# A change to a kernel

A Trainium2 kernel in raw Bass. Each change is traced through the code before it is run; then its result is given, and at the end why.

## The inputs

From the reference program:

~~~python
D_MODEL = 1024
BATCH = 1
SEQ = 512
DEPTH = 1
MEM_LEN = 256
D_MIX = D_MODEL
DN_HEAD_DIM = 128
DN_HEADS = (D_MIX // 2) // DN_HEAD_DIM
D_DN = DN_HEADS * DN_HEAD_DIM
D_RG = D_MIX - D_DN
RG_BLOCKS = 4
RG_BLOCK_W = D_RG // RG_BLOCKS
RG_C = 8.0
CONV_WIDTH = 4
CHUNK = 64
XA_HEADS = 4
XA_HEAD_DIM = D_MODEL // XA_HEADS
N_EXPERTS = 32
TOP_K = 4
D_FF = D_MODEL
SWIGLU_LIMIT = 7.0
SWIGLU_ALPHA = 1.702
MOE_BLOCK = 128
EPS = 1e-6
kernel_name = "hybrid_deltanet_rglru_memxattn_moe"
~~~

The reference program's inputs, by name, type and shape:

~~~text
x: float32 [1, 512, 1024]
mem: float32 [1, 256, 1024]
norm_mix: float32 [1, 1024]
w_in: float32 [1, 1024, 3080]
dn_conv: float32 [1, 4, 1536]
dn_a_log: float32 [1, 4]
dn_dt_bias: float32 [1, 4]
dn_norm: float32 [1, 128]
rg_conv: float32 [1, 4, 512]
rg_conv_b: float32 [1, 512]
rg_w_a: float32 [1, 4, 128, 128]
rg_b_a: float32 [1, 4, 128]
rg_w_x: float32 [1, 4, 128, 128]
rg_b_x: float32 [1, 4, 128]
rg_lambda: float32 [1, 512]
w_out: float32 [1, 1024, 1024]
norm_cross: float32 [1, 1024]
norm_mem: float32 [1, 1024]
w_cq: float32 [1, 1024, 1024]
w_ckv: float32 [1, 1024, 2048]
w_co: float32 [1, 1024, 1024]
norm_moe: float32 [1, 1024]
w_router: float32 [1, 1024, 32]
b_router: float32 [1, 32]
w_gate: float32 [1, 32, 1024, 1024]
b_gate: float32 [1, 32, 1024]
w_up: float32 [1, 32, 1024, 1024]
b_up: float32 [1, 32, 1024]
w_down: float32 [1, 32, 1024, 1024]
b_down: float32 [1, 32, 1024]
norm_final: float32 [1024]
~~~

## The kernel

This version passes the check below. Parts that the changes do not touch are left out, as marked.

~~~python
import math
from contextlib import ExitStack
import concourse.bass as bass
from concourse import mybir
ALU = mybir.AluOpType
ACT = mybir.ActivationFunctionType
AX_X = mybir.AxisListType.X
F32 = mybir.dt.float32
BF16 = mybir.dt.bfloat16
F32R = mybir.dt.float32r
I32 = mybir.dt.int32
U32 = mybir.dt.uint32
# ... lines 13 to 15 left out
def build_layer(nc, x, mem, norm_mix, w_in, dn_conv, dn_a_log, dn_dt_bias, dn_norm, rg_conv, rg_conv_b,
# ... lines 17 to 22 left out
    HALF = KT // 2
# ... lines 24 to 49 left out
    with ExitStack() as ctx:
# ... lines 51 to 54 left out
        ps = ctx.enter_context(nc.psum_tensor("ps", [P, 8, 512], F32))
        def quarters(bank):
            return ps[:, bank, :].rearrange("p (c f) -> p c f", c=4)
# ... lines 58 to 61 left out
        xs_t, hs_t = (sb(n, [P, 4, P]) for n in ("xs_t", "hs_t"))
# ... lines 63 to 68 left out
        ident = sb("ident", [P, P])
# ... lines 70 to 181 left out
        ba_done, ba_ready, g_ready, gp_done, gp_ready = sem("ba_done"), sem("ba_ready"), sem("g_ready"), sem("gp_done"), sem("gp_ready")
# ... lines 183 to 210 left out
        hst_done, HST_DONE, hst_ready, HST_READY = gp_done, 1, ba_done, 2
# ... lines 212 to 218 left out
        down_done, y_ready, rows_there = sem("down_done"), sem("y_ready"), sem("rows_there")
# ... lines 220 to 385 left out
        def _(pool):
# ... lines 387 to 392 left out
            link(pool.memset(ident[:], 0.0))
            pool.affine_select(out=ident[:], in_=ident[:], compare_op=ALU.not_equal, fill=1.0, base=0,
# ... lines 395 to 539 left out
            def block_rows_out(b):
                pool.wait_ge(y_ready, at(b, 2, 2))
# ... lines 542 to 618 left out
        def _(act):
# ... lines 620 to 638 left out
            def norm_rows(src, s, waits=()):
# ... lines 640 to 646 left out
                act.activation(xn[:, s % 2], src, ACT.Copy, scale=rstd[:, s:s + 1]).then_inc(xn_ready, 1)
            def piece_hi(f):
# ... lines 649 to 654 left out
                act.activation(parts_of(f, 0), piece(f), ACT.Copy).then_inc(wfh_ready, 1)
            def normed_hi(s, src):
                t = (s if s < NT else s - MT) % NT
                act.wait_ge(tr_evac, 2 * (s + 1))
                act.activation(act_hi[:, :, t * P:(t + 1) * P], src[:, :, t * P:(t + 1) * P], ACT.Copy).then_inc(ah_ready, 1)
# ... lines 660 to 676 left out
            def tap(j, r, nj, bias):
# ... lines 678 to 680 left out
                if bias is None:
                    act.activation(chan[:, j], ps[:, j % 6], ACT.Copy, scale=w3).then_inc(tap_ready, 1)
# ... lines 683 to 692 left out
            def sums_of(j):
                act.wait_ge(l2_done, j + 1)
                act.activation(chan[:, 16 + j], ps[:, 6 + j % 2], ACT.Copy).then_inc(l2_evac, 1)
            for j in range(24):
# ... lines 697 to 731 left out
                if j == 1:
                    act.wait_ge(bias_split, 1)
                    act.activation(b_hi, b_f, ACT.Copy).then_inc(bias_split, 1)
# ... lines 735 to 764 left out
            def rg_hi(n):
                act.wait_ge(rg_done, n + 1)
                act.activation(act_hi[:, n], chan[:, 20 + n], ACT.Copy).then_inc(ah_ready, 1)
            for h in range(H):
                act.wait_ge(x1t_done, h + 1)
                act.activation(y_m[:, h], ps[:, X1_BANK[h]], ACT.Copy).then_inc(y1_ready, 1)
            for i in range(24):
# ... lines 772 to 776 left out
                act.activation(q_m[:, i % 2], ps[:, 3 * (i % 2)], ACT.Copy).then_inc(qm_ready, 1)
                if 2 <= i < 22:
                    act.wait_ge(x1t_done, H + i - 1)
                    act.activation(x_m[:, (i - 2) % 4], ps[:, 3 * (i % 2) + 2], ACT.Copy).then_inc(x_lev, 1)
# ... lines 781 to 791 left out
            for h in range(H):
                act.wait_ge(wt_done, h + 1)
                act.activation(chan[:, 4 + h], ps[:, 6 + h % 2], ACT.Copy, scale=-1.0).then_inc(wt_ready, 1)
            for c in range(NT):
                for h in range(H):
# ... lines 797 to 799 left out
                    act.activation(vnew[:, h * P:(h + 1) * P], ps[:, h % 2, 0:P], ACT.Copy).then_inc(vn_ready, 1)
# ... lines 801 to 811 left out
            for h in range(H):
# ... lines 813 to 815 left out
                act.activation(act_hi[:, (6, 7, 4, 5)[h]], chan[:, 12 + h], ACT.Copy).then_inc(ah_ready, 1)
# ... lines 817 to 824 left out
            for m in range(MT):
                ms = slice(m * P, (m + 1) * P)
                act.wait_ge(tr_evac, 2 * (NT + m + 1))
                act.activation(mem_hi[:, :, ms], mem_t[:, :, ms], ACT.Copy).then_inc(ah_ready, 1)
# ... lines 829 to 832 left out
            def v_copy(i):
                act.wait_ge(mk_mm, 9 + i)
                act.activation(extra[:, 4 + i // 2 + 2 * (i % 2)], ps[:, i], ACT.Copy).then_inc(mk_evac, 1)
            piece_hi(F_CK)
            piece_hi(F_CK + 1)
            for i in range(KT):
                act.wait_ge(mk_mm, i + 1)
                act.activation(extra[:, 0:4, :].rearrange("p a t -> p (a t)")[:, i * M:(i + 1) * M], ps[:, i % 4, 0:M], ACT.Copy).then_inc(mk_evac, 1)
# ... lines 841 to 858 left out
            def query_copy(i):
                act.wait_ge(*used(F_CQ + i))
                act.activation(chan[:, i], ps[:, i % 2], ACT.Copy).then_inc(q_evac, 1)
# ... lines 862 to 872 left out
            def prob_copies(h):
                for m in range(MT):
                    act.wait_ge(pt_mm, 2 * h + m + 1)
                    act.activation(chan[:, 8 + 2 * h + m], ps[:, 4 + m], ACT.Copy).then_inc(pt_evac, 1)
            def value_hi(h):
                for i in (2 * h, 2 * h + 1):
                    act.wait_ge(o_mm, i + 1)
                    act.activation(act_hi[:, i], ps[:, 6 + i % 2], ACT.Copy).then_inc(ah_ready, 1)
# ... lines 881 to 915 left out
                link(act.activation(sq_scr[:, 512:D], resid[:, t, 512:D], ACT.Square, accum_out=ss[:, s:s + 1]))
                act.activation(rms[:, s:s + 1], ss[:, s:s + 1], ACT.Sqrt, scale=1.0 / D, bias=rms[:, s:s + 1]).then_inc(stat_ready, 1)
            def scaled_h2(t):
                s = 2 * NT + MT + t
                act.wait_ge(rows_ready, t + 1)
                act.wait_ge(rstd_ready, s + 1)
                act.activation(row_buf[t], row_buf[t], ACT.Copy, scale=rstd[:, s:s + 1]).then_inc(xn_ready, 1)
            def hi(c, block=None):
                m = (GM + c // KT) % 3
                k = c % KT
                if c % KT == 0:
                    slot = 2 * m
                    act.wait_ge(w_in_slot[slot], base[m] + 16 if block is None else at(block, 32, base[m] + 16))
                act.activation(split_w(c, 0), ring[:, m, k], ACT.Copy).then_inc(hi_ready, 1)
            def hi_free(c, n):
                act.wait_ge(split_used, at(n, SPLIT, c - NSPLIT + 1))
            for c in range(3, N_CO):
                if c < N_CO - 2:
                    piece_hi(F_CO + c + 2)
                if c in (8, 10):
                    norm_h2(c // 2 - 4)
                if c in (11, 13):
                    scaled_h2((c - 11) // 2)
            half_h2(2)
            half_h2(3)
            hi(0)
            hi(1)
            rest_h2(2)
            rest_h2(3)
            scaled_h2(2)
            scaled_h2(3)
            act.wait_ge(co_mm, 8)
            hi(2)
            hi(3)
            act.wait_ge(top_ready, NT + 1)
            act.activation(gates[:], gates[:], ACT.Exp).then_inc(gexp_ready, 1)
            act.wait_ge(lg_mm, NT)
            hi(4)
            hi(5)
            xt = ps[:, 6:8, :].rearrange("p b f -> p (b f)")
            for i in range(2):
                act.wait_ge(hn_out[i], 16 * (NT // 2))
            act.wait_ge(x0_mm, 1)
            act.activation(x_hi[:, 0:512], xt[:, 0:512], ACT.Copy).then_inc(x0_hi, 1)
            act.wait_ge(xgt_done, 1)
            act.activation(x_hi[:, 512:D], xt[:, 512:D], ACT.Copy).then_inc(xhi_ready, 1)
            act.wait_ge(codes_ready, 1)
            n_pairs = act.value_load(nblocks[0:1, 0:1], min_val=MIN_PAIRS, max_val=SLOTS - 1)
            def expert_hi(b):
                for c in range(NSPLIT, 13):
                    hi_free(c, b)
                    hi(c, b)
                act.wait_ge(split_used, at(b, SPLIT, KT))
                act.activation(gs, ps[:, 0:2, :].rearrange("p b f -> p (b f)"), ACT.Sigmoid, scale=1.702).then_inc(sg_ready, 1)
                for c in range(13, 22):
                    hi_free(c, b)
                    hi(c, b)
                for i in range(2):
                    act.wait_ge(hidt_done, at(b, 2, i + 1))
                    act.activation(hid_hi[:, i * 512:(i + 1) * 512], ps[:, 2 + i], ACT.Copy).then_inc(hidhi_ready, 1)
                act.wait_ge(xs_done, b[0] + (XS + 1))
                act.activation(xs_t[:], quarters(6), ACT.Copy).then_inc(xs_ready, 1)
                for c in range(22, SPLIT):
                    hi_free(c, b)
                    hi(c, b)
            def next_x_hi(b):
                act.wait_ge(xgt_done, at(b, 1, 2))
                act.activation(x_hi[:], xt, ACT.Copy).then_inc(xhi_ready, 1)
            def scaled_rows(b):
                act.wait_ge(gate_in, at(b, 16, 16))
                for i in range(2):
                    act.wait_ge(*((down_done, at(b, 1, 1)) if i == 0 else (split_used, at(b, SPLIT, SPLIT))))
                    act.activation(y_sb[:, i * 512:(i + 1) * 512], ps[:, 4 + i], ACT.Copy, scale=gate_sb[:]).then_inc(y_ready, 1)
            def next_hi(c, b):
                hi_free(SPLIT + c, b)
                if c == 0:
                    act.wait_ge(w_in_slot[2 * GM], at(b, 32, base[GM] + 48))
                act.activation(split_w(c, 0), ring[:, GM, c], ACT.Copy).then_inc(hi_ready, 1)
            def half_gate(n):
                act.wait_ge(s_used, n * 3 + (S_USED + 1))
# ... lines 996 to 1002 stand in the diff
                act.activation(y_s[:], ps[:, 4], ACT.Copy, scale=gate_s).then_inc(ys_ready, 1)
            with act.Fori(0, n_pairs) as n:
                expert_hi((n, 0))
                scaled_rows((n, 0))
                half_gate(n)
                half_hidden(n)
                next_x_hi((n, 0))
                for c in range(NSPLIT):
                    if c == NSPLIT - 1:
                        half_scaled(n)
                    next_hi(c, (n, 0))
            expert_hi((n_pairs, 0))
            scaled_rows((n_pairs, 0))
            act.wait_ge(gain_in, 16 * 4)
            act.wait_ge(split_used, at((n_pairs, 0), SPLIT, SPLIT - NSPLIT + 1))
            act.activation(bd_parts[0:3 * E], bd_rows[0:3 * E], ACT.Copy).then_inc(bias_split, 1)
            half_gate(n_pairs)
            act.wait_ge(xgt_done, n_pairs + 2)
            act.activation(g_stack, ps[0:3 * E, 6, :], ACT.Copy).then_inc(xhi_ready, 1)
            half_hidden(n_pairs)
            half_scaled(n_pairs)
            for t in range(NT):
                act.wait_ge(sum_ready, SUM + t + 1)
                if t >= 1:
                    act.wait_ge(stat_ready, 14 + t)
                link(act.activation(up, resid_end[:, t], ACT.Square, accum_out=ss[:, t:t + 1]))
                act.activation(rms[:, t:t + 1], ss[:, t:t + 1], ACT.Sqrt, scale=1.0 / D, bias=eps_t).then_inc(stat_ready, 1)
        @block.tensor
        def _(pe):
            def transposes(s, first=None):
                pe.wait_ge(xn_ready, s + 1)
                for b in range(2):
                    bank = (2 * (s % 2) + 4 if first is None else first) + b
                    if first is not None:
                        pe.wait_ge(h1_ready, 4)
                    else:
                        pe.wait_ge(tr_evac, 2 * (s - 2) + b + 1)
                    for k in range(4):
                        last = pe.transpose(quarters(bank)[:, k], xn[:, s % 2, (4 * b + k) * P:(4 * b + k + 1) * P], ident[:])
                    last.then_inc(tr_done, 1)
            def fill_wait(n, bank):
                for _ in range(n):
                    pe.matmul(ps[:, bank, 0:2 * P], sel[:, 0], sel[:, :, :].rearrange("p j f -> p (j f)"), start=True, stop=True)
            pe.wait_ge(sel_ready, 1)
            fill_wait(40, 1)
            pe.wait_ge(consts_ready, 3)
            for t in range(NT):
                pe.wait_ge(resid_in[t], 16)
                pe.wait_ge(xn_ready, t + 1)
                for b in range(2):
                    bank = 2 * (t % 2) + 4 + b
                    if t >= 2:
                        pe.wait_ge(tr_evac, 2 * (t - 2) + b + 1)
                    for k in range(4):
                        last = pe.matmul(quarters(bank)[:, k], resid[:, t, (4 * b + k) * P:(4 * b + k + 1) * P], diag[:, t], start=True, stop=True)
                    last.then_inc(tr_done, 1)
                if t == 0:
                    pe.wait_ge(par_in, 16 * 11)
                    pe.transpose(ps[:, 0, 0:P], par_rows[:], ident[:]).then_inc(par_t, 1)
            pe.wait_ge(par_ready, 1)
            pe.wait_ge(tr_evac, 2 * NT)
            pe.wait_ge(ba_in, 16)
            for k in range(KT):
                last = pe.matmul(ps[0:2 * H, 7], w_ba[:, k], chan[:, k], start=(k == 0), stop=(k == KT - 1))
            last.then_inc(ba_done, 1)
            def ba_tokens():
                pe.wait_ge(ba_ready, 1)
                for t in range(NT):
                    last = pe.transpose(ps[:, 7, 8 * t:8 * t + 8], ba_t[:, t * P:(t + 1) * P], ident[0:2 * H, 0:2 * H])
                last.then_inc(ba_done, 1)
            def by_channels(f, o, a_hi=act_hi, a_lo=act_lo):
                for k in range(KT):
                    for w, a in ((0, a_hi), (1, a_hi), (0, a_lo)):
                        last = pe.matmul(o, parts_of(f, w)[:, k], a[:, k], start=(k == 0 and w == 0 and a is a_hi),
                                         stop=(k == KT - 1 and a is a_lo))
                return last
            for j in range(24):
                pe.wait_ge(al_ready, NT)
                pe.wait_ge(wfl_ready, j + 1)
                if j >= 6:
# ... lines 1083 to 1108 left out
            def head_products(h):
                for w in range(4):
                    if h > 0:
                        pe.wait_ge(kk_evac, 4 * (h - 1) + w + 1)
                    for c in range(4):
                        kc = chan[:, 4 + h, c * P:(c + 1) * P]
                        o = quarters(4 + w)[:, c]
# ... lines 1116 to 1119 left out
                        elif w == 2:
                            last = pe.transpose(o, kc, ident[:])
                        else:
                            last = pe.transpose(o, chan[:, 8 + h, c * P:(c + 1) * P], ident[:])
                    last.then_inc(kk_done, 1)
            def first_inverse(h):
                pe.wait_ge(x1_ready, h + 1)
                for c in range(4):
                    last = pe.transpose(quarters(X1_BANK[h])[:, c], quart(x_m[:, h])[:, c], ident[:])
# ... lines 1129 to 1148 left out
            def level_q(i):
# ... lines 1150 to 1155 left out
                for c in range(4):
                    last = pe.matmul(quarters(3 * (i % 2))[:, c], quart(as_m[:, i % 2])[:, c], quart(y_m[:, h])[:, c], start=True, stop=True)
                last.then_inc(qm_done, 1)
            def level_p(i):
# ... lines 1160 to 1165 left out
                for c in range(4):
                    qc, xc = quart(q_m[:, i % 2])[:, c], quart(x_m[:, h])[:, c]
                    last = pe.matmul(quarters(3 * (i % 2) + 1)[:, c], xc, qc, start=True, stop=True)
                last.then_inc(p_done, 1)
            def level_t(i):
# ... lines 1171 to 1173 left out
                for c in range(4):
                    last = pe.transpose(quarters(3 * (i % 2) + 2)[:, c], quart(y_m[:, i % 4])[:, c], ident[:])
# ... lines 1176 to 1183 left out
            for h in range(H):
# ... lines 1185 to 1187 left out
                for c in range(4):
                    last = pe.matmul(quarters(6 + h % 2)[:, c], quart(chan[:, 4 + h])[:, c], quart(y_m[:, h])[:, c], start=True, stop=True)
# ... lines 1190 to 1192 left out
            for c in range(NT):
# ... lines 1194 to 1204 left out
                for h in range(H):
# ... lines 1206 to 1208 left out
                    o = quarters(4 + h)[:, c]
# ... lines 1210 to 1288 left out
            def prob_transposes(h):
                pe.wait_ge(p_ready, h + 1)
                pr = xn[:, h % 2].rearrange("p (t m) -> p t m", t=NT)
                for m in range(MT):
                    if h >= 1:
                        pe.wait_ge(pt_evac, 2 * (h - 1) + m + 1)
                    for t in range(NT):
                        last = pe.transpose(quarters(4 + m)[:, t], pr[:, t, m * P:(m + 1) * P], ident[:])
# ... lines 1297 to 1334 left out
            def h2_transposes(t, b, bank, count):
                pe.wait_ge(h2_ready, (2 if t < 2 else 6) + t % 2 + 1 if b == 1 else (4 if t < 2 else 5 + t % 2))
                pe.wait_ge(tr_evac, 2 * (2 * NT + MT) + count)
                for k in range(4):
                    last = pe.transpose(quarters(bank)[:, k], resid[:, t, (4 * b + k) * P:(4 * b + k + 1) * P], ident[:])
# ... lines 1340 to 1381 left out
            for b in range(2):
                for k in range(4):
                    for t in range(NT):
                        rk = row_buf[t][:, (4 * b + k) * P:(4 * b + k + 1) * P]
                        last = pe.matmul(quarters(6 + b)[:, k], rk, oh_first[:, t], start=(t == 0), stop=(t == NT - 1))
                last.then_inc(x0_mm if b == 0 else xgt_done, 1)
            def gathered_transposes(halves=(0, 1)):
                for b in halves:
                    for k in range(4):
                        last = pe.transpose(quarters(6 + b)[:, k], xg[:, (4 * b + k) * P:(4 * b + k + 1) * P], ident[:])
                if b == 1:
                    last.then_inc(xgt_done, 1)
# ... lines 1394 to 1399 left out
            pe.wait_ge(tab_step, 2)
            pe.matmul(ps[0:1, 4, 0:2 * SLOTS], extra[:, 7, 484:485], ident[:, 0:2 * SLOTS], start=True, stop=True).then_inc(tab_mm, 1)
            pe.wait_ge(codes_ready, 1)
            n_pairs = pe.value_load(nblocks[0:1, 0:1], min_val=MIN_PAIRS, max_val=SLOTS - 1)
            UP_BIAS = 4
            def bias_rows(j):
                for i in range(2):
                    last = pe.matmul(ps[:, 2 * j + i], sel[:, j], bias4[:, i * 512:(i + 1) * 512], start=True, stop=False)
                return last
            pe.wait_ge(bias4_in, 16)
            bias_rows(0)
            def expert(b):
                def tile(bank, c, i, a, last_k):
                    for part, (w, xp) in enumerate(((0, a[0]), (1, a[0]), (0, a[1]))):
                        o = pe.matmul(ps[:, bank + i], xp[:, c % KT * P:(c % KT + 1) * P], split_w(c, w)[:, i * 512:(i + 1) * 512],
                                      start=False, stop=(last_k and part == 2))
                    return o
                x_parts = (x_hi, x_lo)
                pe.wait_ge(xlo_ready, at(b, 1, 1))
                for j in range(2):
                    for k in range(KT if j == 0 else KT - 3):
                        c = KT * j + k
                        pe.wait_ge(lo_ready, at(b, SPLIT, c + 1))
                        if c == UP_BIAS:
                            bias_rows(1).then_inc(bias4_used, 1)
                        for xp, part in ((x_hi, 0), (x_hi, 1), (x_lo, 0)):
                            for i in range(2):
                                last = pe.matmul(ps[:, 2 * j + i], xp[:, k * P:(k + 1) * P], split_w(c, part)[:, i * 512:(i + 1) * 512],
                                                 start=False, stop=(k == KT - 1 and xp is x_lo))
                        last.then_inc(split_used, 1)
                for i in range(2):
                    for c in range(GU - 3, GU):
                        if i == 0:
                            pe.wait_ge(lo_ready, at(b, SPLIT, c + 1))
                        last = tile(2, c, i, x_parts, c == GU - 1)
                        if i == 1:
                            last.then_inc(split_used, 1)
                    if i == 0:
                        last.then_inc(up_half, 1)
                pe.wait_ge(xs_in, b[0] * 16 + 16)
                for k in range(4):
                    last = pe.transpose(quarters(6)[:, k], xg_s[:, k * P:(k + 1) * P], ident[:])
                last.then_inc(xs_done, 1)
                hk = hid.rearrange("t (h p k) -> t h k p", h=2, k=HALF)
                for h in range(2):
                    pe.wait_ge(hid_ready, at(b, 2, h + 1))
                    for k in range(4):
                        last = pe.transpose(quarters(2 + h)[:, k], hk[:, h, k], ident[:])
                    last.then_inc(hidt_done, 1)
                    if h == 0:
                        pe.wait_ge(bias_s_in, b[0] * 16 + 16)
                        for j in range(2):
                            last = pe.matmul(ps[:, j], sel_s[:, j], bias_s[:], start=True, stop=False)
                        last.then_inc(s_front, 1)
                pe.wait_ge(ys_ready, b[0] + YS)
                for k in range(KT):
                    c = GU + k
                    pe.wait_ge(lo_ready, at(b, SPLIT, c + 1))
                    if k % HALF == 0:
                        pe.wait_ge(hidhi_ready, at(b, 2, k // HALF + 1))
                    for xp, part in ((hid_hi, 0), (hid_hi, 1), (hid_lo, 0)):
                        if xp is hid_lo and k % HALF == 0:
                            pe.wait_ge(hidlo_ready, at(b, 2, k // HALF + 1))
                        for i in range(2):
                            last = pe.matmul(ps[:, 4 + i], xp[:, k * P:(k + 1) * P], split_w(c, part)[:, i * 512:(i + 1) * 512],
                                             start=(k == 0 and xp is hid_hi and part == 0), stop=(k == KT - 1 and xp is hid_lo))
                            if k == KT - 1 and xp is hid_lo and i == 0:
                                last.then_inc(down_done, 1)
                    last.then_inc(split_used, 1)
            def half_block(n, last_block=False):
                def columns(bank, j, x):
                    pe.wait_ge(w_in_slot[2 * ((GM + j) % 3)], n * 32 + (base[(GM + j) % 3] + 32))
                    for c in range(KT):
                        for i in range(2):
                            last = pe.matmul(ps[i * HP:(i + 1) * HP, bank], x[:, c % HALF, c // HALF * HP:(c // HALF + 1) * HP],
                                             ring[:, (GM + j) % 3, c, i * 512:(i + 1) * 512], start=(j == 2 and c == 0), stop=(c == KT - 1))
                    last.then_inc(s_used, 1)
                pe.wait_ge(xs_ready, n + (XS + 1))
                columns(0, 0, xs_t)
                columns(1, 1, xs_t)
# ... lines 1480 to 1485 stand in the diff
                        last = pe.transpose(ps[0:3 * E, 6, t * P:(t + 1) * P], g_parts[:, t], ident[:])
                    last.then_inc(xgt_done, 1)
                pe.wait_ge(hids_ready, n + (HS + 1))
                hk = hid_s[:, :].rearrange("t (p k) -> t k p", k=HALF)
# ... lines 1490 to 1502 stand in the diff
                    for t in range(2):
# ... lines 1504 to 1510 stand in the diff
            def last_bias(t, i):
                pe.matmul(ps[:, LAST_BANKS[t][i]], g_stack[:, t * P:(t + 1) * P], bd_parts[0:3 * E, i * 512:(i + 1) * 512], start=True, stop=False)
            pe.wait_ge(sel_s_ready, SEL_S)
            with pe.Fori(0, n_pairs) as n:
                expert((n, 0))
                half_block(n)
            expert((n_pairs, 0))
            half_block(n_pairs, last_block=True)
            pe.wait_ge(iota_ready, 3)
            pe.wait_ge(ys_ready, n_pairs + (YS + 1))
            for t in range(NT):
                if t == 3:
                    last_bias(3, 0)
                for i in range(2):
                    last = pe.matmul(ps[:, LAST_BANKS[t][i]], last_oh[i * HP:(i + 1) * HP, t * P:(t + 1) * P], y_s[i * HP:(i + 1) * HP, :],
                                     start=False, stop=True)
                last.then_inc(sum_mm, 1)
        @block.vector
        def _(dve):
            chain = [0]
            def link(ins):
                chain[0] += 1
                ins.then_inc(dve_c, 1)
                dve.wait_ge(dve_c, chain[0])
            dve.memset(par_rows[:], 0.0).then_inc(par_clear, 1)
            dve.memset(eps_t, EPS).then_inc(par_clear, 1)
            def recip_rms(s):
                dve.wait_ge(stat_ready, s + 1)
                dve.reciprocal(rstd[:, s:s + 1], rms[:, s:s + 1]).then_inc(rstd_ready, 1)
            def evac_t(s, gain, dst, first=None):
                for b in range(2):
                    dve.wait_ge(tr_done, 2 * s + b + 1)
                    g = par[:, gain + 4 * b:gain + 4 * b + 4].unsqueeze(2).to_broadcast([P, 4, P])
                    bank = (2 * (s % 2) + 4 if first is None else first) + b
                    dve.tensor_tensor(dst(b), quarters(bank), g, ALU.mult).then_inc(tr_evac, 1)
            dve.wait_ge(consts_ready, 3)
            dve.tensor_copy(sel[:], extra[:, 7, 0:2 * P].rearrange("p (j f) -> p j f", j=2)).then_inc(sel_ready, 1)
            def piece_lo(f):
                dve.wait_ge(wfh_ready, f + 1)
                dve.tensor_tensor(parts_of(f, 1), piece(f), parts_of(f, 0), ALU.subtract).then_inc(wfl_ready, 1)
            def normed_lo(t, count, src):
                dve.wait_ge(ah_ready, count)
                ts = slice(t * P, (t + 1) * P)
                dve.tensor_tensor(act_lo[:, :, ts], src[:, :, ts], act_hi[:, :, ts], ALU.subtract).then_inc(al_ready, 1)
            for t in range(NT + 2):
                if t < NT:
                    recip_rms(t)
                    dve.wait_ge(rstd_ready, t + 1)
                    dve.tensor_scalar(diag[:, t], ident[:], rstd[:, t:t + 1], None, ALU.mult).then_inc(xn_ready, 1)
                if t == 1:
                    dve.wait_ge(par_t, 1)
                    dve.tensor_copy(par[:], ps[:, 0, 0:P]).then_inc(par_ready, 1)
                    dve.wait_ge(par_ready, 1)
                if t >= 2:
                    evac_t(t - 2, R_MIX, lambda b: chan[:, 4 * b:4 * b + 4, (t - 2) * P:(t - 1) * P])
            for t in (1, 3):
                normed_lo(t, t + 1, chan[:, 0:8])
            piece_lo(0)
            piece_lo(1)
            dve.wait_ge(ba_done, 1)
            dve.tensor_copy(ba_t, ps[0:2 * H, 7]).then_inc(ba_ready, 1)
            bt = ps[:, 7, 0:32].rearrange("p (c w) -> p w c", c=4)
            v3 = lambda a: a.rearrange("p (h c) -> p h c", h=4)
            def gates_of_ba():
                dve.wait_ge(ba_done, 2)
                dve.wait_ge(small_in, 16 * 4)
                dve.tensor_copy(v3(beta), bt[:, 0:4])
                dve.tensor_tensor(v3(sp_in[:, 0:16]), bt[:, 4:8], dtb.unsqueeze(2).to_broadcast([P, 4, 4]), ALU.add)
                link(dve.tensor_scalar(sp_in[:, 16:20], par[:, R_LAM:R_LAM + 4], -1.0, None, ALU.mult))
                dve.scalar_tensor_tensor(out=sp_s, in0=sp_in, scalar=-1.0, in1=sp_in, op0=ALU.mult, op1=ALU.max).then_inc(sp_ready, 1)
                dve.wait_ge(exp_small, 1)
                link(dve.tensor_scalar(sp_s, sp_e, 2.0, None, ALU.add))
                link(dve.reciprocal(sp_s, sp_s))
                link(dve.tensor_tensor(sp_s, sp_s, sp_e, ALU.mult))
                link(dve.tensor_tensor(sp_s2, sp_s, sp_s, ALU.mult))
                link(dve.tensor_scalar(sp_e, sp_s2, 1.0 / 17, None, ALU.mult))
                for d in (15, 13, 11, 9, 7, 5, 3):
                    link(dve.scalar_tensor_tensor(out=sp_e, in0=sp_e, scalar=1.0 / d, in1=sp_s2, op0=ALU.add, op1=ALU.mult))
                link(dve.scalar_tensor_tensor(out=sp_e, in0=sp_e, scalar=1.0, in1=sp_s, op0=ALU.add, op1=ALU.mult))
                link(dve.tensor_scalar(sp_e, sp_e, 2.0, None, ALU.mult))
# ... lines 1591 to 1636 left out
            for h in range(H):
# ... lines 1638 to 1640 left out
                link(dve.tensor_tensor(quart(a_m[:, h]), quarters(h), g4.to_broadcast([P, 4, P]), ALU.subtract))
                dve.tensor_tensor(kdf[:, 4 * h:4 * h + 4].unsqueeze(2), quarters(h)[:, :, P - 1:P], g4, ALU.subtract).then_inc(kd_in, 1)
# ... lines 1643 to 1647 left out
            def first_level(h):
                dve.wait_ge(as_ready, h + 1)
                dve.tensor_tensor(quart(x_m[:, h]), ident[:].unsqueeze(1).to_broadcast([P, 4, P]), quart(as_m[:, h % 2]), ALU.subtract).then_inc(x1_ready, 1)
            for h in range(H):
# ... lines 1652 to 1654 left out
                for c in range(4):
                    ins = dve.scalar_tensor_tensor(out=quart(a_m[:, h])[:, c], in0=quarters(4)[:, c], scalar=beta[:, 4 * h + c:4 * h + c + 1],
# ... lines 1657 to 1660 left out
                dve.tensor_tensor(quart(qkt[:, h]), quarters(5), quart(qkt[:, h]), ALU.mult).then_inc(kk_evac, 1)
                dve.wait_ge(kk_done, 4 * h + 3)
                dve.tensor_tensor(quart(chan[:, 4 + h]), quarters(6), bc(beg), ALU.mult)
                if h == 0:
                    dve.wait_ge(kdf_ready, 2)
                dve.tensor_tensor(quart(kdec[:, h]), quarters(6), bc(kdf), ALU.mult).then_inc(kk_evac, 1)
                dve.wait_ge(kk_done, 4 * h + 4)
                dve.tensor_tensor(quart(chan[:, 8 + h]), quarters(7), bc(beta), ALU.mult).then_inc(kk_evac, 1)
# ... lines 1669 to 1815 left out
            def evac_h2(t, b, bank, count):
                dve.wait_ge(tr_done, 2 * S2 + count)
                dve.tensor_copy(chan[:, 16 + 4 * b:20 + 4 * b, t * P:(t + 1) * P], quarters(bank)).then_inc(tr_evac, 1)
# ... lines 1819 to 1949 left out
            dve.wait_ge(xhi_ready, 1)
            dve.tensor_tensor(x_lo[:, 512:D], xt[:, 512:D], x_hi[:, 512:D], ALU.subtract).then_inc(xlo_ready, 1)
            dve.wait_ge(tab_mm, 1)
            free = extra[:, 2, P:P + E * CAP + 1]
            link(dve.tensor_scalar(free[:, 0:E * CAP], ps[:, 3, 0:E * CAP], 0.0, ef[:, 417:418], ALU.is_equal, ALU.mult))
            dve.memset(free[:, E * CAP:E * CAP + 1], float(NOBODY))
            link(dve.scalar_tensor_tensor(out=free[:, 0:E * CAP], in0=ps[:, 3, 0:E * CAP], scalar=-1.0, in1=free[:, 0:E * CAP], op0=ALU.add, op1=ALU.add))
            link(dve.tensor_copy(row_tab, free))
            dve.tensor_scalar(tok_tab, row_tab, 2, None, ALU.arith_shift_right).then_inc(tab_step, 1)
            dve.wait_ge(acc_in, 16 * NT)
            dve.tensor_copy(row_tab_s, row_tab)
            dve.tensor_scalar(tok_tab_s, row_tab, 2, 1, ALU.arith_shift_right, ALU.arith_shift_left).then_inc(tab_s_ready, 1)
            lo(4, 5)
            dve.wait_ge(gexp_ready, 1)
            link(dve.tensor_reduce(top[:, 40:44], gates[:], AX_X, ALU.add))
            link(dve.reciprocal(top[:, 40:44], top[:, 40:44]))
            link(dve.tensor_tensor(gates[:], gates[:], top[:, 40:44].unsqueeze(2).to_broadcast([P, NT, TOPK]), ALU.mult))
            dve.wait_ge(tab_mm, 2)
            link(dve.tensor_scalar(extra[0:1, 7, 416:416 + 2 * SLOTS], ps[0:1, 4, 0:2 * SLOTS], float(E * CAP), None, ALU.add))
            link(dve.tensor_copy(codes[:], extra[0:1, 7, 416:416 + 2 * SLOTS]))
            link(dve.tensor_scalar(experts[:], codes[:], 2, None, ALU.arith_shift_right))
            dve.tensor_scalar(experts[:], experts[:], E - 1, None, ALU.min).then_inc(codes_ready, 1)
            lo(5, 6)
            dve.wait_ge(codes_ready, 1)
            n_pairs = dve.value_load(nblocks[0:1, 0:1], min_val=MIN_PAIRS, max_val=SLOTS - 1)
            def gate_table():
                one = extra[:, 5, 256:512].rearrange("p (t k e) -> p t k e", t=2, k=TOPK)
                for t in range(0, NT, 2):
                    for u in range(2):
                        ins = dve.tensor_tensor(one[:, u], e_row.unsqueeze(1).to_broadcast([P, TOPK, E]),
                                                tf4[:, t + u].unsqueeze(2).to_broadcast([P, TOPK, E]), ALU.is_equal)
                    link(ins)
                    for u in range(2):
                        ins = dve.tensor_tensor(one[:, u], one[:, u], gates[:, t + u].unsqueeze(2).to_broadcast([P, TOPK, E]), ALU.mult)
                    link(ins)
                    for u in range(2):
                        ins = dve.tensor_reduce(g_parts[:, t + u, 2 * E:3 * E], one[:, u].rearrange("p k e -> p e k"), AX_X, ALU.add)
                    link(ins)
                for c in range(2):
                    ins = dve.tensor_copy(g_parts[:, :, E * c:E * (c + 1)].bitcast(F32R), g_parts[:, :, 2 * E:3 * E])
                link(ins)
                dve.tensor_tensor(g_parts[:, :, 2 * E:3 * E], g_parts[:, :, 2 * E:3 * E], g_parts[:, :, 0:E], ALU.subtract).then_inc(iota_ready, 1)
            def expert_lo(b):
                for c in range(NSPLIT, 13):
                    lo(c, at(b, SPLIT, c + 1))
                dve.wait_ge(sg_ready, at(b, 1, 1))
                dve.tensor_tensor(gs, ps[:, 0:2, :].rearrange("p b f -> p (b f)"), gs, ALU.mult).then_inc(gs_ready, 1)
                for c in range(13, 18):
                    lo(c, at(b, SPLIT, c + 1))
                for i in range(2):
                    hs = slice(i * 512, (i + 1) * 512)
                    if i == 0:
                        dve.wait_ge(up_half, at(b, 1, 1))
                        dve.wait_ge(gs_ready, at(b, 1, 1))
                    else:
                        dve.wait_ge(split_used, at(b, SPLIT, GU))
                    dve.tensor_scalar(up[:, hs], ps[:, 2 + i], 8.0, -6.0, ALU.min, ALU.max).then_inc(up_ready, 1)
                    dve.wait_ge(up_ready, at(b, 2, i + 1))
                    dve.scalar_tensor_tensor(out=hid[:, hs], in0=gs[:, hs], scalar=CLIP, in1=up[:, hs], op0=ALU.min, op1=ALU.mult).then_inc(hid_ready, 1)
                lo(18, at(b, SPLIT, 19))
                for i in range(2):
                    dve.wait_ge(hidhi_ready, at(b, 2, i + 1))
                    dve.tensor_tensor(hid_lo[:, i * 512:(i + 1) * 512], ps[:, 2 + i], hid_hi[:, i * 512:(i + 1) * 512], ALU.subtract).then_inc(hidlo_ready, 1)
                    if i == 0:
                        lo(19, at(b, SPLIT, 20))
                lo(20, at(b, SPLIT, 21))
                lo(21, at(b, SPLIT, 22))
                for c in range(22, SPLIT):
                    lo(c, at(b, SPLIT, c + 1))
            def next_x_lo(b):
                dve.wait_ge(xhi_ready, at(b, 1, 2))
                dve.tensor_tensor(x_lo[:], xt, x_hi[:], ALU.subtract).then_inc(xlo_ready, 1)
            def next_lo(b):
                for c in range(NSPLIT):
                    lo(c, at(b, SPLIT, SPLIT + c + 1))
            def half_hidden(n):
                dve.wait_ge(sgs_ready, n + (HS + 1))
                dve.tensor_tensor(gs_s[:], ps[:, 0], gs_s[:], ALU.mult).then_inc(gss_ready, 1)
                dve.wait_ge(s_used, n * 3 + (S_USED + 2))
                dve.tensor_scalar(up_s[:], ps[:, 1], 8.0, -6.0, ALU.min, ALU.max).then_inc(ups_ready, 1)
# ... lines 2030 to 2035 stand in the diff
                next_x_lo((n, 0))
                next_lo((n, 0))
            expert_lo((n_pairs, 0))
            gate_table()
            dve.wait_ge(bias_split, 4)
            dve.tensor_tensor(bd_parts[E:2 * E], bd_rows[E:2 * E], bd_parts[E:2 * E], ALU.subtract).then_inc(bias_split, 1)
            half_hidden(n_pairs)
            def scaled(t):
                dve.wait_ge(stat_ready, 15 + t)
                dve.reciprocal(rstd[:, t:t + 1], rms[:, t:t + 1]).then_inc(rstd_ready, 1)
                dve.wait_ge(rstd_ready, 15 + t)
                if t == 0:
                    dve.wait_ge(nf_in, 16)
                dve.scalar_tensor_tensor(out=resid_end[:, t], in0=resid_end[:, t], scalar=rstd[:, t:t + 1], in1=nf_row, op0=ALU.mult, op1=ALU.mult).then_inc(fin_ready, 1)
            for t in range(NT):
                dve.wait_ge(resid_in[t], 32)
                dve.wait_ge(sum_mm, SUM_MM + t + 1)
                b = LAST_BANKS[t][0]
                dve.tensor_tensor(resid_end[:, t], resid_end[:, t], ps[:, b:b + 2, :].rearrange("p b f -> p (b f)"), ALU.add).then_inc(sum_ready, 1)
                if t >= 2:
                    scaled(t - 2)
            scaled(2)
            scaled(3)
_INS = ["x", "mem", "norm_mix", "w_in", "dn_conv", "dn_a_log", "dn_dt_bias", "dn_norm", "rg_conv", "rg_conv_b",
        "rg_w_a", "rg_b_a", "rg_w_x", "rg_b_x", "rg_lambda", "w_out", "norm_cross", "norm_mem", "w_cq", "w_ckv",
        "w_co", "norm_moe", "w_router", "b_router", "w_gate", "b_gate", "w_up", "b_up", "w_down", "b_down",
        "norm_final"]
def kernel(**inputs):
    import numpy as _np
    import concourse.bacc as _bacc
    from concourse import mybir as _mybir
    from concourse.bass_utils import run_bass_kernel_spmd as _run
    nc = _bacc.Bacc("TRN2", target_bir_lowering=False, num_devices=1)
    arrays, args = {}, []
    for name in _INS:
        a = _np.ascontiguousarray(inputs[name])
        arrays[f"in_{name}_dram"] = a
        args.append(nc.dram_tensor(f"in_{name}_dram", a.shape, _mybir.dt.from_np(a.dtype), kind="ExternalInput").ap())
    shape = inputs["x"].shape
    args.append(nc.dram_tensor("out_0_dram", shape, _mybir.dt.float32, kind="ExternalOutput").ap())
    build_layer(nc, *args)
    r = _run(nc, [arrays], core_ids=[0])
    return r.results[0]["out_0_dram"]
~~~

## The check

Each version is built for the chip and then run in the instruction-level simulator with its race detector on. The run must end, and the outputs must be finite and agree with the reference within bounds. A version can fail by a data race, a semaphore race, a deadlock, NaN or inf, wrong values, a read of memory that it has not written, or a refusal by the build. The simulator fills memory that was never written with NaN and refuses most reads of bytes that still belong to an earlier tile.

## Change 1, to the kernel above

~~~diff
--- before.py
+++ after.py
@@ -996,7 +996,7 @@
                 act.activation(gs_s[:], ps[:, 0], ACT.Sigmoid, scale=1.702).then_inc(sgs_ready, 1)
             def half_hidden(n):
                 act.wait_ge(hst_done, n + (HST_DONE + 1))
-                act.activation(hs_t[:], quarters(2), ACT.Copy).then_inc(hst_ready, 1)
+                act.activation(hs_t[:, 0:2], quarters(2)[:, 0:2], ACT.Copy).then_inc(hst_ready, 1)
             def half_scaled(n):
                 act.wait_ge(gates_in, n * 16 + 16)
                 act.wait_ge(s_used, n * 3 + (S_USED + 3))
@@ -1480,6 +1480,8 @@
                 if not last_block:
                     pe.wait_ge(xg_in, n * 16 + 16)
                     gathered_transposes((0,))
+                    pe.wait_ge(y_ready, n * 2 + 2)
+                    gathered_transposes((1,))
                 else:
                     pe.wait_ge(iota_ready, 2)
                     for t in range(NT):
@@ -1490,13 +1492,12 @@
                 for k in range(HALF):
                     last = pe.transpose(quarters(2)[:, k], hk[:, k], ident[:])
                 last.then_inc(hst_done, 1)
-                pe.wait_ge(y_ready, n * 2 + 2)
                 if not last_block:
-                    gathered_transposes((1,))
                     pe.wait_ge(bias4_in, n * 16 + 32)
                     bias_rows(0)
-                    pe.wait_ge(hst_ready, n + (HST_READY + 1))
+                    pe.wait_ge(hst_ready, n * 2 + (HST_READY + 2))
                 else:
+                    pe.wait_ge(y_ready, n * 2 + 2)
                     pe.wait_ge(xhi_ready, n_pairs + 2)
                     pe.wait_ge(bias_split, 5)
                     pe.wait_ge(hidlo_ready, n * 2 + 2)
@@ -1504,7 +1505,7 @@
                         for i in range(2):
                             last_bias(t, i)
                     last_bias(3, 1)
-                    pe.wait_ge(hst_ready, n + (HST_READY + 1))
+                    pe.wait_ge(hst_ready, n * 2 + (HST_READY + 2))
                     last_bias(2, 0)
                     last_bias(2, 1)
                 columns(4, 2, hs_t)
@@ -2030,6 +2031,8 @@
                 dve.wait_ge(gss_ready, n + (HS + 1))
                 dve.wait_ge(ups_ready, n + (HS + 1))
                 dve.scalar_tensor_tensor(out=hid_s[:], in0=gs_s[:], scalar=CLIP, in1=up_s[:], op0=ALU.min, op1=ALU.mult).then_inc(hids_ready, 1)
+                dve.wait_ge(hst_done, n + (HST_DONE + 1))
+                dve.tensor_copy(hs_t[:, 2:4], quarters(2)[:, 2:4]).then_inc(hst_ready, 1)
             with dve.Fori(0, n_pairs) as n:
                 expert_lo((n, 0))
                 half_hidden(n)
~~~

### Trace

1. The hunks in order.
 - ACT `half_hidden`: copies only `hs_t[:, 0:2]` from `quarters(2)[:, 0:2]` (PSUM bank 2, columns 0-255), one `hst_ready` increment.
 - PE, not last: `y_ready >= n*2+2` and `gathered_transposes((1,))` (bank 7, `xgt_done`) move ahead of the `hids_ready` wait.
 - PE after `hst_done`: the old `y_ready` wait goes; the last-block branch gets its own; both `hst_ready` waits become `n*2 + (HST_READY + 2)`.
 - DVE `half_hidden`: waits `hst_done`, then copies `hs_t[:, 2:4]` from bank 2, columns 256-511, and increments `hst_ready`.

2. Semaphore count. `hst_ready` is `ba_done` with HST_READY = 2: the PE increments it after the `w_ba` matmuls and again in `ba_tokens`, giving 2. Block n adds one from ACT and one from DVE. Trip 0 ends at 4 and waits for 4; trip 1 ends at 6 and waits for 6; the last ends at 2*n_pairs+4, the value waited for. Could two increments of one engine meet a wait meant for both? ACT's next copy needs `hst_done` at n+3, raised by the PE only after this wait. Each wait therefore needs both engines, and the count is sound.

3. `hst_done` is `gp_done` with offset 1: block n waits n+2, so 2 on trip 0, and DVE uses the same value as ACT. A second waiting engine consumes nothing. The DVE copy reads fp32 PSUM and writes SBUF, legal for VectorE with one PSUM input.

4. Could the new DVE wait form a cycle? The PE reaches `last.then_inc(hst_done, 1)` after `hids_ready`, which DVE raises on the line just before its new wait. The PE's earlier `y_ready` wait needs ACT's `scaled_rows`, which precedes ACT's `half_hidden` and needs `down_done`, `split_used` and `gate_in`. The first two come from `expert`, already issued by the PE; the DMA side is in left-out lines, but the preceding `xg_in` wait is unchanged. No cycle appears in the printed lines.

5. Does the moved transpose overwrite live data? `gathered_transposes((1,))` writes bank 7. Its old reader, `x_lo` over `xt`, preceded the expert through `xlo_ready`; bank 6 was released by `xs_ready`, waited for before the columns. `xgt_done` rises earlier, but ACT's `next_x_hi` follows its `half_hidden` and reads banks 6-7 after the transposes complete. This closes.

6. What else did the removed `y_ready` wait guard? `columns(4, 2, hs_t)` writes bank 4, read by `scaled_rows`. In the loop the wait now stands earlier; in the last block it stands in the `else`. Both precede the columns. `bias_rows(0)` writes banks 0 and 1, whose half-block readers finished before `hids_ready`.

7. Buffer `hs_t`: the halves 0:2 and 2:4 are disjoint and together cover all four quarters. The PE reads them after both increments. The next overwrite follows a later `hst_done`; the Trainium skill's TensorE page states that matmuls complete in program order, so the former columns are done. Bank 2 is next written by PE `bias_rows(1)` or `last_bias(2, ...)`, after both readers.

8. Are the two readers ordered against each other? ACT has `act.wait_ge(hst_done, n + (HST_DONE + 1))` then reads bank 2; DVE has the same wait and value, then reads bank 2. Nothing links the two copies: neither waits on `hst_ready` or on another signal of the other. All 128 partitions are touched by both, so every quadrant is shared. DVE has just issued `hids_ready`; ACT has normally finished `half_gate`. One increment releases both on trip 0, in the middle trips and in the last block.

9. Disjoint columns do not help. The PSUM page of the Trainium skill says that ScalarE-read with VectorE-read on one bank and quadrant raises `PSUM_COLLISION`, even at disjoint columns. Elsewhere the printed code chains such readers: `sgs_ready` orders the ACT and DVE reads of bank 0, and `hidhi_ready` those of banks 2 and 3. Here that link is absent.

10. Weighing: counts, coverage, progress and the moved transposes hold. The unordered ACT and DVE reads of bank 2 are the only fault found, and they are released together on every trip. The forecast is a PSUM bank conflict at the first half block; the remaining doubt is whether the detector counts two reads.

Verdict before the run: it fails with a data race (chance of passing: 32 in 100).

### Result

The version failed with a data race.

~~~text
PsumBankConflict: PSUM bank conflict (core 0): Activation READ(ps) and the earlier DVE READ(ps) both use PSUM bank 2, partitions 0-31, and nothing orders them: the earlier instruction is DVE instruction #540 and engine Activation is only synchronized with DVE instructions through #539.
Prior Instruction I-6758 : DVE TensorCopy wait:S[gp_done]>=R[DVE_tmp_6744] out=[dt.float32@hs_t_set+256:[[512, 128], [1, 256]]] in=[dt.float32@ps_set+1280:[[4096, 128], [1, 256]]]  update:S[ba_done]++1
Current Instruction I-1912 : ACT Activation wait:S[gp_done]>=R[Activation_tmp_1880] out=[dt.float32@hs_t_set:[[512, 128], [1, 256]]] in=[dt.float32@ps_set+1024:[[4096, 128], [1, 256]], 0, 1, 0] func=ActivationFunctionType.Copy  update:S[ba_done]++1
~~~

## Trying a fix

Steps 8 and 9 found it. Activation I-1912 is the `hs_t[:, 0:2]` copy, and I-6758, DVE #540, is the `hs_t[:, 2:4]` copy; ACT is ordered only through #539. Splitting by partitions keeps both copies concurrent without a shared quadrant of bank 2.

~~~diff
--- before.py
+++ after.py
@@ -997,5 +997,5 @@
             def half_hidden(n):
                 act.wait_ge(hst_done, n + (HST_DONE + 1))
-                act.activation(hs_t[:, 0:2], quarters(2)[:, 0:2], ACT.Copy).then_inc(hst_ready, 1)
+                act.activation(hs_t[0:P // 2], quarters(2)[0:P // 2], ACT.Copy).then_inc(hst_ready, 1)
             def half_scaled(n):
                 act.wait_ge(gates_in, n * 16 + 16)
@@ -2033,5 +2033,5 @@
                 dve.scalar_tensor_tensor(out=hid_s[:], in0=gs_s[:], scalar=CLIP, in1=up_s[:], op0=ALU.min, op1=ALU.mult).then_inc(hids_ready, 1)
                 dve.wait_ge(hst_done, n + (HST_DONE + 1))
-                dve.tensor_copy(hs_t[:, 2:4], quarters(2)[:, 2:4]).then_inc(hst_ready, 1)
+                dve.tensor_copy(hs_t[P // 2:P], quarters(2)[P // 2:P]).then_inc(hst_ready, 1)
             with dve.Fori(0, n_pairs) as n:
                 expert_lo((n, 0))
~~~

ACT reads partitions 0-63 and DVE 64-127, so they share no quadrant of bank 2, and together they fill `hs_t`. Both increments and the waits of `n * 2 + (HST_READY + 2)` stay as they were. The message names partitions 0-31, which points to a check by quadrant; a check by whole bank would refuse the pair again. A second fault behind the moved transposes is the other doubt, and a smaller one. Chance of passing: 88 in 100.

The patched version passed the check.

The pass shows that the check lets ACT and DVE read bank 2 unordered when they share no quadrant, so it does not go by whole bank. The patch cures the fault and keeps both copies free to overlap, with the counts unchanged. It gives up the split by column quarters. Making DVE wait for ACT's `hst_ready` increment would be another place to mend, at the price of that overlap. The patched version was not run on a chip.

## Why change 1 failed

Two engines that access one PSUM bank and quadrant must be ordered, reads included, even at disjoint columns. The rule comes from the message and from the PSUM page of the Trainium skill. Before the change ACT alone copied bank 2 into `hs_t`, so no pair existed here.

A chip would be harmed when the copies overlap: the page measured colliding readers mostly getting wrong data. This kernel on a chip: not run.

The trace in hindsight. The forecast was right. Steps 8 and 9 decided it, and both hold. The counts of step 2 hold as well: `ba_done` starts the blocks at 2 and reaches 4, 6 and 2*n_pairs+4. Step 7 names `last_bias(2, ...)` as a next writer of bank 2, though `LAST_BANKS` is not printed, and step 4 leaves the DMA side to left-out lines. The result settles step 10's doubt: the detector does count two reads. The patched version keeps the counts and the moved `gathered_transposes((1,))`, and its pass supports steps 2, 4 and 5 in the simulator.

To carry over. When one PSUM evacuation is split between ScalarE and VectorE, check that the two halves lie in different banks (or quadrants) or that a semaphore orders the two reads; disjoint columns are not enough.
